# A change to a kernel

A Trainium2 kernel in Tile. Each change is traced through the code before it is run; then its result is given, and at the end why.

## The inputs

From the reference program:

~~~python
D_MODEL = 1024
BATCH = 1
SEQ = 256
DEPTH = 2
N_HEADS = 8
HEAD_DIM = 128
D_ATTN = N_HEADS * HEAD_DIM
Q_BLOCK = 128
FORGET_BIAS = 2.0
D_RNN = D_MODEL
N_RNN_BLOCKS = 16
RNN_BLOCK = D_RNN // N_RNN_BLOCKS
CONV_WIDTH = 4
LRU_C = 8.0
D_FF = 2816
NORM_EPS = 1e-6
SPLIT_POINTS = (
    D_ATTN,
    2 * D_ATTN,
    3 * D_ATTN,
    3 * D_ATTN + N_HEADS,
    3 * D_ATTN + N_HEADS + D_RNN,
    3 * D_ATTN + N_HEADS + 2 * D_RNN,
    3 * D_ATTN + N_HEADS + 2 * D_RNN + D_MODEL,
)
N_IN = 3 * D_ATTN + N_HEADS + 2 * D_RNN + 2 * D_MODEL
kernel_name = "fox_rglru_macaron_hybrid"
_drawn_inputs = setup_inputs
def setup_inputs(seed: int = 0) -> dict:
    key = jax.random.key(seed)
    ks = jax.random.split(key, 24)
    L, D, F = DEPTH, D_MODEL, D_FF
    nrm = lambda k, shape, fan_in: jax.random.normal(k, shape, jnp.float32) * (fan_in ** -0.5)
    gain = lambda k, shape: 1.0 + 0.02 * jax.random.normal(k, shape, jnp.float32)
    bias = lambda k, shape: 0.02 * jax.random.normal(k, shape, jnp.float32)
    x = jax.random.normal(ks[0], (BATCH, SEQ, D), jnp.float32)
    b_in = bias(ks[6], (L, N_IN))
    b_in = b_in.at[:, SPLIT_POINTS[2]:SPLIT_POINTS[3]].add(FORGET_BIAS)
    u = jax.random.uniform(ks[15], (L, D_RNN), jnp.float32, 0.9, 0.999)
    lru_lambda = jnp.log(u) - jnp.log1p(-u)
    return {
        "x": x,
        "ffn1_norm": gain(ks[1], (L, D)),
        "ffn1_w_gate": nrm(ks[2], (L, D, F), D),
        "ffn1_w_up": nrm(ks[3], (L, D, F), D),
        "ffn1_w_down": nrm(ks[4], (L, F, D), F),
        "mix_norm": gain(ks[5], (L, D)),
        "w_in": nrm(ks[7], (L, D, N_IN), D),
        "b_in": b_in,
        "q_norm": gain(ks[8], (L, HEAD_DIM)),
        "k_norm": gain(ks[9], (L, HEAD_DIM)),
        "conv_w": nrm(ks[10], (L, CONV_WIDTH, D_RNN), CONV_WIDTH),
        "conv_b": bias(ks[11], (L, D_RNN)),
        "lru_w_a": nrm(ks[12], (L, N_RNN_BLOCKS, RNN_BLOCK, RNN_BLOCK), RNN_BLOCK),
        "lru_b_a": bias(ks[13], (L, D_RNN)),
        "lru_w_x": nrm(ks[14], (L, N_RNN_BLOCKS, RNN_BLOCK, RNN_BLOCK), RNN_BLOCK),
        "lru_b_x": bias(ks[16], (L, D_RNN)),
        "lru_lambda": lru_lambda,
        "w_o_attn": nrm(ks[17], (L, D_ATTN, D), D_ATTN),
        "w_o_rnn": nrm(ks[18], (L, D_RNN, D), D_RNN),
        "w_out": nrm(ks[19], (L, D, D), D),
        "ffn2_norm": gain(ks[20], (L, D)),
        "ffn2_w_gate": nrm(ks[21], (L, D, F), D),
        "ffn2_w_up": nrm(ks[22], (L, D, F), D),
        "ffn2_w_down": nrm(ks[23], (L, F, D), F),
    }
def setup_inputs(seed=0):
    import zlib
    import numpy as np
    out = dict(_drawn_inputs(seed))
    spreads = {}
    factors = {'ffn1_norm': 4.309,
     'mix_norm': 4.306,
     'q_norm': 8.0,
     'k_norm': 8.0,
     'conv_b': 2.833,
     'lru_b_a': 8.0,
     'lru_b_x': 8.0,
     'ffn2_norm': 5.256}
    for name, (base, spread) in spreads.items():
        noise = np.random.default_rng([zlib.crc32(name.encode()), seed]).standard_normal(out[name].shape)
        drawn = base * np.exp(spread * noise) if base else spread * noise
        out[name] = __import__('jax').numpy.asarray(drawn.astype(out[name].dtype))
    for name, factor in factors.items():
        out[name] = (out[name] * factor).astype(out[name].dtype)
    return out
~~~

## The kernel

This version passes the check below. Parts that the changes do not touch are left out, as marked.

~~~python
import heapq
import math
import numpy as np
import concourse.bass as bass
import concourse.bacc as bacc
import concourse.tile as tile
from concourse import mybir
from concourse.bass_utils import run_bass_kernel_spmd
F32 = mybir.dt.float32
F32R = mybir.dt.float32r
AF = mybir.ActivationFunctionType
ALU = mybir.AluOpType
AX = mybir.AxisListType
L, S, D, F, H, HD = 2, 256, 1024, 2816, 8, 128
NG = F // 256
EPS = 1e-6
N_IN = 7176
OFF = {"q": 0, "k": 1024, "v": 2048, "f": 3072, "xr": 3080, "gr": 4104, "gA": 5128, "gR": 6152}
# ... lines 19 to 26 stand in the diff
    __slots__ = ("half", "fn", "done")
    def __init__(self, half, fn, done=()):
        self.half, self.fn, self.done = half, fn, list(done)
class Trunk:
    def __init__(self, ctx, tc, ws, x, xT, prm, wf, wbd, b_in, out):
        self.tc, self.nc = tc, tc.nc
        self.ws, self.x_in, self.xT_in, self.prm, self.wf, self.wbd, self.b_in, self.out = (
            ws, x, xT, prm, wf, wbd, b_in, out)
        pool = lambda name, **k: ctx.enter_context(tc.tile_pool(name=name, **k))
        self.const = pool("const", bufs=1)
        self.sb = pool("sb", bufs=1)
        self.ps = pool("ps", bufs=1, space=bass.MemoryType.PSUM)
# ... lines 39 to 94 stand in the diff
    def run(self):
        steps = self.steps
        first, last = {}, {}
# ... lines 98 to 113 stand in the diff
                    self.load_piece(loaded)
                    loaded += 1
                self.split_half(j)
            self.resume_due(s)
# ... lines 118 to 125 stand in the diff
        self.xl = self.t([128, 8, 256], "xl", 1, F32R)
    def rstd(self, ss, n, mean_of):
        r = self.t([128, 8], "rst", 12)[:, :n]
        self.nc.vector.tensor_scalar(r, ss, 1.0 / mean_of, EPS, op0=ALU.mult, op1=ALU.add)
# ... lines 130 to 142 stand in the diff
        cols = slice(t * 128, (t + 1) * 128)
# ... lines 144 to 194 stand in the diff
                                pattern=[[1, 128]], channel_multiplier=-1)
        ones = c.tile([128, 128], F32, name="ones")
        nc.gpsimd.memset(ones, 1.0)
        self.tri = c.tile([128, 128], F32R, name="tri_r")
# ... lines 199 to 206 stand in the diff
        nc.vector.tensor_scalar(sp, lam, -1.0, 0.0, op0=ALU.mult, op1=ALU.max)
# ... lines 208 to 215 stand in the diff
        tmp = lambda: self.t([128, 16], "tiny", 8)[:, :n].rearrange("p (a b) -> p a b", a=shape[1])
        a, e, d, s, z, q = (tmp() for _ in range(6))
        nc.vector.scalar_tensor_tensor(a, y, -1.0, y, op0=ALU.mult, op1=ALU.max)
        nc.scalar.activation(e, a, AF.Exp, scale=-1.0)
        nc.vector.tensor_scalar(d, e, 2.0, None, op0=ALU.add)
# ... lines 221 to 223 left out
        nc.vector.tensor_scalar(q, z, 1.0 / 15, None, op0=ALU.mult)
        for j in range(6, 0, -1):
            nc.vector.scalar_tensor_tensor(q, q, 1.0 / (2 * j + 1), z, op0=ALU.add, op1=ALU.mult)
        nc.vector.scalar_tensor_tensor(q, q, 1.0, s, op0=ALU.add, op1=ALU.mult)
        nc.vector.tensor_scalar(q, q, 2.0, None, op0=ALU.mult)
# ... lines 229 to 235 stand in the diff
            banks = {}
            def step(h, t):
                def fn(wh, wl):
                    if h == 0:
                        banks[t] = self.gu()
                    for kk in range(2):
# ... lines 242 to 270 stand in the diff
                down_steps([g - 1])
        down_steps([NG - 2, NG - 1])
    def glu(self, g, t, banks, st):
        nc = self.nc
        bank, r = banks[t], self.r[t]
# ... lines 276 to 296 stand in the diff
            if last:
                nc.sync.dma_start(out=self.out[t, :, w], in_=self.x[:, t, w])
        if last:
            return
        yield 2
        nl, nxt = (l, "mix") if name == "ffn1" else (l + 1, "ffn1")
# ... lines 303 to 316 stand in the diff
                    if h == 0:
                        banks[t] = self.gu()
                    for kk in range(2):
                        k, w = 2 * h + kk, slice(kk * 512, (kk + 1) * 512)
                        self.mm3(banks[t], *lhs(k, t), wh[:, w], wl[:, w], k == 0, k == 7)
                return Step(j + h, fn, [done(t, banks)] if h == 3 else [])
            order = [(h, t) for t in range(2) for h in range(4)] if tfirst else [(h, t) for h in range(4) for t in range(2)]
# ... lines 324 to 333 stand in the diff
        m_lhs = lambda k, t: (M["mh"][:, k, c(t)], M["ml"][:, k, c(t)])
        for n in range(2):
            group(y_lhs, lambda t, b, n=n: self.on_ya(M, n, t, b))
        for n in range(2):
# ... lines 338 to 380 stand in the diff
        mm(pt[:, 8:16], self.ones, fh[:, 0], start=True, stop=False)
        mm(pt[:, 8:16], self.ones, fl[:, 0], start=False, stop=False)
        mm(pt[:, 8:16], self.tri, fh[:, 1], start=False, stop=False)
        mm(pt[:, 8:16], self.tri, fl[:, 1], start=False, stop=True)
        nc.vector.tensor_copy(self.cpad[:, 0:16], pt[:, 0:16])
# ... lines 386 to 448 stand in the diff
        qh, ql, kh, kl = M["q", 0, n], M["q", 1, n], M["k", 0, n], M["k", 1, n]
        cb, cc = M["cb"], M["c"]
        dp = self.t([128, 384], "dp", 2)
        nc.vector.tensor_scalar(dp[:, 0:128], cb[:, 0, h], cc[:, h:h + 1], None, op0=ALU.subtract)
        nc.vector.tensor_scalar(dp[:, 128:384].rearrange("p (a b) -> p a b", a=2), cb[:, :, h], cc[:, 8 + h:9 + h], None,
                                op0=ALU.subtract)
# ... lines 455 to 461 stand in the diff
        nm = self.t([128, 2], "nm", 3)
        sm = self.t([128, 2], "sm", 3)
        blocks = (slice(0, 128), slice(128, 384))
        for i, b in enumerate(blocks):
# ... lines 466 to 621 stand in the diff
        self.transpose_x(t, n, M["p"][:, P_G["ffn2"]:P_G["ffn2"] + 8])
        if n == 1:
# ... lines 624 to 630 stand in the diff
            self.ffn(l, "ffn2")
# ... lines 632 to 634 left out
def _ffn_pieces(wg, wu, wd):
    gu = np.concatenate([wg.reshape(D, NG, 256), wu.reshape(D, NG, 256)], axis=2)
    gu = gu.reshape(2, 4, 128, NG, 512).transpose(3, 0, 2, 1, 4).reshape(NG, 2, 128, 2048)
    dn = wd.reshape(NG, 2, 128, D).transpose(0, 2, 1, 3).reshape(NG, 128, 2048)
    out = []
    for g in range(NG):
        out.append(gu[g])
        if 1 <= g < NG - 1:
            out.append(dn[g - 1:g])
    out.append(dn[NG - 2:])
    return out
def _weights(a):
    out = []
    for l in range(L):
        out += _ffn_pieces(a["ffn1_w_gate"][l], a["ffn1_w_up"][l], a["ffn1_w_down"][l])
        for nm, n in PROJ:
            out.append(_block(a["w_in"][l][:, OFF[nm]:OFF[nm] + 1024], n))
        for nm in ("w_o_attn", "w_o_rnn", "w_out"):
            out += [_block(a[nm][l], n) for n in range(2)]
        out += _ffn_pieces(a["ffn2_w_gate"][l], a["ffn2_w_up"][l], a["ffn2_w_down"][l])
# ... lines 655 to 665 stand in the diff
    for g, nm in enumerate(("lru_w_a", "lru_w_x")):
        w = a[nm].reshape(L, 2, 4, 2, 64, 64)
        for i in range(2):
            out[:, :, i, :, :, g, i, :] = w[:, :, :, i].transpose(0, 1, 3, 2, 4)
    return out.reshape(L, 2, 128, 4, 2, 128)
def kernel(**inputs):
    from contextlib import ExitStack
    a = {k: np.asarray(v) for k, v in inputs.items()}
    x = a["x"].reshape(S, D)
    arrays = {
        "ws": _weights(a),
        "x": x.reshape(2, 128, D),
        "xT": x.reshape(S, 8, 128).transpose(2, 1, 0),
        "prm": _params(a),
        "wf": a["w_in"][:, :, OFF["f"]:OFF["f"] + 8].reshape(L, 8, 128, 8).transpose(0, 2, 1, 3),
        "wbd": _block_diagonal(a),
        "b_in": a["b_in"],
# ... lines 683 to 685 left out
    args = [nc.dram_tensor(k, v.shape, mybir.dt.from_np(v.dtype), kind="ExternalInput").ap() for k, v in arrays.items()]
    out = nc.dram_tensor("out", (2, 128, D), F32, kind="ExternalOutput").ap()
# ... lines 688 to 690 left out
    return r.results[0]["out"].reshape(1, S, D)
~~~

## The check

Each version is built for the chip and then run in the instruction-level simulator with its race detector on. The run must end, and the outputs must be finite and agree with the reference within bounds. A version can fail by a data race, a semaphore race, a deadlock, NaN or inf, wrong values, a read of memory that it has not written, or a refusal by the build. The simulator fills memory that was never written with NaN and refuses most reads of bytes that still belong to an earlier tile. Tile gives a tile its slot at its first write; tiles of one tag take their slots in the order in which the code first writes them, while other ready work may be reordered; a deadlock over slots is found when the kernel is built.

## Change 1, to the kernel above

~~~diff
--- before.py
+++ after.py
@@ -19,8 +19,9 @@
 PROJ = [("xr", 0), ("xr", 1), ("q", 0), ("k", 0), ("v", 0), ("q", 1), ("k", 1), ("v", 1),
         ("gr", 0), ("gr", 1), ("gA", 0), ("gA", 1), ("gR", 0), ("gR", 1)]
 P_G = {"ffn1": 0, "mix": 8, "ffn2": 16}
-P_QN, P_KN, P_CW, P_CB, P_BA, P_BX, P_LAM, P_BXR, P_BGR, NP_ = 24, 25, 26, 58, 66, 74, 82, 90, 98, 106
+P_QN, P_KN, P_CW, P_CB, P_BA, P_BX, P_LAM, NP_ = 24, 25, 26, 58, 66, 74, 82, 90
 LEAD = 5
+WARM = 12
 def f32(ap):
     return ap.bitcast(F32)
 class Step:
@@ -39,56 +40,63 @@
         self.dram = pool("dram", bufs=1, space=bass.MemoryType.DRAM)
         ctx.enter_context(tc.manual_schedule())
         self.steps, self.heap, self.seq = [], [], 0
-        self.n_pieces = 0
+        self.n_pieces = self.n_gu = self.n_tmp = 0
         self.now = 0
-        self.hl = {}
+        self.hl, self.r, self.lo_on_pool = {}, {}, set()
     def t(self, shape, tag, bufs, dt=F32):
         return self.sb.tile(shape, dt, tag=tag, name=tag, bufs=bufs)
-    def acc(self):
-        return self.ps.tile([128, 512], F32, tag="acc", name="acc", bufs=4)
+    def slot(self, n, shape, dt=F32):
+        tl = self.t([128, 1036], f"R{n}", 1, dt)[:, :math.prod(shape)]
+        if len(shape) == 1:
+            return tl
+        names = "abcd"[:len(shape)]
+        return tl.rearrange(f"p ({' '.join(names)}) -> p {' '.join(names)}", **dict(zip(names, shape)))
+    def bank(self, b):
+        return self.ps.tile([128, 512], F32, tag=f"B{b}", name=f"B{b}", bufs=1)
     def gu(self):
-        return self.ps.tile([128, 512], F32, tag="gu", name="gu", bufs=3)
-    def tp(self):
-        return self.ps.tile([128, 512], F32, tag="T", name="T", bufs=1)
-    def rn(self, shape, dt=F32):
-        return self.t(shape, "rn", 8, dt)
-    def s2(self, shape, dt=F32):
-        return self.t(shape, "s2", 4, dt)
+        self.n_gu += 1
+        return self.bank(4 + self.n_gu % 3)
+    def tmp(self):
+        self.n_tmp += 1
+        return self.bank((7, 0, 1, 2, 3)[self.n_tmp % 5])
+    def s2(self, shape):
+        return self.t(shape, "s2", 4)
     def mm3(self, out, ah, al, bh, bl, start, stop):
         mm = self.nc.tensor.matmul
         mm(out, ah, bh, start=start, stop=False)
         mm(out, ah, bl, start=False, stop=False)
         mm(out, al, bh, start=False, stop=stop)
-    def split(self, hi, lo, src):
+    def split(self, hi, lo, src, pool=False):
         self.nc.scalar.copy(hi, src)
-        self.nc.vector.tensor_sub(lo, src, f32(hi))
+        (self.nc.gpsimd if pool else self.nc.vector).tensor_sub(lo, src, f32(hi))
+    def advance(self, gen):
+        try:
+            n = next(gen)
+        except StopIteration:
+            return
+        self.spawn(gen, self.now + n)
     def spawn(self, gen, at):
         self.seq += 1
         heapq.heappush(self.heap, (at, self.seq, gen))
+    def until(self, step):
+        return max(1, step - self.now)
     def resume_due(self, s):
         while self.heap and self.heap[0][0] <= s:
             at, _, gen = heapq.heappop(self.heap)
-            self.now = max(at, s) if s < 10 ** 9 else at
-            try:
-                n = next(gen)
-            except StopIteration:
-                continue
-            self.spawn(gen, self.now + n)
+            self.now = min(at, s) if s >= 10 ** 9 else s
+            self.advance(gen)
     def piece(self):
         self.n_pieces += 1
         return 2 * (self.n_pieces - 1)
-    def load_piece(self, p):
-        raw = self.t([128, 2048], "wr", 3)
-        self.raw[p] = raw
-        if p == 0:
-            for h in range(2):
-                self.nc.sync.dma_start(out=raw[:, h * 1024:(h + 1) * 1024], in_=self.ws[p, :, h * 1024:(h + 1) * 1024])
-        else:
-            self.nc.sync.dma_start(out=raw, in_=self.ws[p])
+    def load_piece(self, p, h=None):
+        if p not in self.raw:
+            self.raw[p] = self.t([128, 2048], "wr", 3)
+        w = slice(0, 2048) if h is None else slice(h * 1024, (h + 1) * 1024)
+        self.nc.sync.dma_start(out=self.raw[p][:, w], in_=self.ws[p, :, w])
     def split_half(self, j):
         hi = self.t([128, 1024], "wh", 4, F32R)
         lo = self.t([128, 1024], "wl", 4, F32R)
-        self.split(hi, lo, self.raw[j // 2][:, (j % 2) * 1024:(j % 2 + 1) * 1024])
+        self.split(hi, lo, self.raw[j // 2][:, (j % 2) * 1024:(j % 2 + 1) * 1024], j in self.lo_on_pool)
         self.hl[j] = (hi, lo)
         if j % 2:
             del self.raw[j // 2]
@@ -98,16 +106,14 @@
         for s, st in enumerate(steps):
             first.setdefault(st.half, s)
             last[st.half] = s
-        n_half = 2 * self.n_pieces
         at = {}
         prev = 0
-        for j in range(n_half):
+        for j in range(2 * self.n_pieces):
             e = max(first[j] - LEAD, prev, last[j - 4] + 1 if j >= 4 else 0)
             assert e <= first[j], (j, e, first[j])
             at.setdefault(e, []).append(j)
             prev = e
-        self.raw = {}
-        loaded = 0
+        loaded = 2
         for s, st in enumerate(steps):
             for j in at.get(s, ()):
                 while loaded < self.n_pieces and loaded <= j // 2 + 2:
@@ -118,8 +124,9 @@
             st.fn(*self.hl[st.half])
             if last[st.half] == s:
                 del self.hl[st.half]
+            self.now = s
             for gen in st.done:
-                self.spawn(gen, s + 1)
+                self.advance(gen)
         self.resume_due(10 ** 9)
     def new_xT(self):
         self.xh = self.t([128, 8, 256], "xh", 1, F32R)
@@ -130,13 +137,13 @@
         self.nc.gpsimd.tensor_tensor(r, r, self.mhalf[:, :n], op=ALU.pow)
         return r
     def stats(self, t):
-        junk = self.t([128, 1024], "junk", 1)
+        junk = self.slot(0, [1024])
         ss = self.t([128, 1], "ss", 4)
         self.nc.scalar.activation(junk, self.x[:, t], AF.Square, accum_out=ss)
         self.r[t] = self.rstd(ss, 1, D)
     def transpose_x(self, t, n, g):
         nc = self.nc
-        pt = self.acc()
+        pt = self.tmp()
         for j in range(4):
             nc.tensor.transpose(pt[:, j * 128:(j + 1) * 128], self.x[:, t, n * 512 + j * 128:n * 512 + (j + 1) * 128],
                                 self.ident)
@@ -144,51 +151,73 @@
         for j in range(4):
             k = n * 4 + j
             nc.scalar.activation(self.xh[:, k, cols], pt[:, j * 128:(j + 1) * 128], AF.Copy, scale=g[:, k:k + 1])
-        for j in range(4):
-            k = n * 4 + j
             nc.vector.scalar_tensor_tensor(self.xl[:, k, cols], pt[:, j * 128:(j + 1) * 128], g[:, k:k + 1],
                                            f32(self.xh[:, k, cols]), op0=ALU.mult, op1=ALU.subtract)
-    def transpose4(self, src, hi, lo, scale=None):
-        nc = self.nc
-        pt = self.tp()
+    def transpose4(self, src):
+        pt = self.tmp()
         for j in range(4):
-            nc.tensor.transpose(pt[:, j * 128:(j + 1) * 128], src[:, j * 128:(j + 1) * 128], self.ident)
-        p3 = pt.rearrange("p (a b) -> p a b", a=4)
-        if scale is None:
-            nc.scalar.copy(hi, p3)
-            nc.vector.tensor_sub(lo, p3, f32(hi))
-        else:
-            nc.scalar.activation(hi, p3, AF.Copy, scale=scale)
-            nc.vector.scalar_tensor_tensor(lo, p3, scale, f32(hi), op0=ALU.mult, op1=ALU.subtract)
+            self.nc.tensor.transpose(pt[:, j * 128:(j + 1) * 128], src[:, j * 128:(j + 1) * 128], self.ident)
+        return pt.rearrange("p (a b) -> p a b", a=4)
     def setup(self):
         nc, c = self.nc, self.const
+        self.cpad = c.tile([128, 128], F32, name="cpad")
+        nc.vector.memset(self.cpad, 0.0)
         self.prm_sb = c.tile([128, L, NP_], F32, name="prm")
-        xraw = [self.rn([128, 4, 256]) for _ in range(2)]
-        nc.scalar.dma_start(out=xraw[0], in_=self.xT_in[:, 0:4])
         nc.scalar.dma_start(out=self.prm_sb, in_=self.prm)
-        nc.scalar.dma_start(out=xraw[1], in_=self.xT_in[:, 4:8])
-        self.x = c.tile([128, 2, D], F32, name="x")
-        for t in range(2):
-            nc.gpsimd.dma_start(out=self.x[:, t], in_=self.x_in[t])
-        self.r = {}
+        self.raw = {}
+        xraw = [self.slot(i, [4, 256]) for i in range(2)]
+        nc.sync.dma_start(out=xraw[0][:, 0:2], in_=self.xT_in[:, 0:2])
+        self.load_piece(0, 0)
+        nc.sync.dma_start(out=xraw[0][:, 2:4], in_=self.xT_in[:, 2:4])
+        self.load_piece(0, 1)
+        nc.sync.dma_start(out=xraw[1], in_=self.xT_in[:, 4:8])
+        self.load_piece(1, 0)
+        self.load_piece(1, 1)
+        warm = self.bank(7)
+        for _ in range(WARM):
+            nc.tensor.matmul(warm[:, 0:128], self.cpad, self.cpad, start=True, stop=True)
         self.ident = c.tile([128, 128], F32, name="ident")
         nc.gpsimd.memset(self.ident, 1.0)
         nc.gpsimd.affine_select(out=self.ident, in_=self.ident, compare_op=ALU.is_equal, fill=0.0, base=0,
                                 pattern=[[-1, 128]], channel_multiplier=1)
+        self.one = c.tile([128, 2], F32, name="one")
+        nc.vector.memset(self.one, 1.0)
         self.mhalf = c.tile([128, 8], F32, name="mhalf")
         nc.vector.memset(self.mhalf, -0.5)
         self.new_xT()
         g = self.prm_sb[:, 0, P_G["ffn1"]:P_G["ffn1"] + 8]
-        for k in range(8):
-            xk = xraw[k // 4][:, k % 4]
-            nc.scalar.activation(self.xh[:, k], xk, AF.Copy, scale=g[:, k:k + 1])
-            nc.vector.scalar_tensor_tensor(self.xl[:, k], xk, g[:, k:k + 1], f32(self.xh[:, k]),
-                                           op0=ALU.mult, op1=ALU.subtract)
-    def setup2(self):
+        xsq = [self.slot(2 + i, [4, 256]) for i in range(2)]
+        def gains(ks):
+            for k in ks:
+                xk = xraw[k // 4][:, k % 4]
+                nc.scalar.activation(self.xh[:, k], xk, AF.Copy, scale=g[:, k:k + 1])
+                nc.vector.scalar_tensor_tensor(self.xl[:, k], xk, g[:, k:k + 1], f32(self.xh[:, k]),
+                                               op0=ALU.mult, op1=ALU.subtract)
+            a, b = xraw[ks[0] // 4], xsq[ks[0] // 4]
+            w = slice(ks[0] % 4, ks[-1] % 4 + 1)
+            nc.gpsimd.tensor_mul(b[:, w], a[:, w], a[:, w])
+        gains((0, 1))
+        def rest():
+            for ks in ((2, 3), (4, 5), (6, 7)):
+                gains(ks)
+                yield 1
+            self.x = c.tile([128, 2, D], F32, name="x")
+            for t in range(2):
+                nc.sync.dma_start(out=self.x[:, t], in_=self.x_in[t])
+            yield self.until(6)
+            pt = self.bank(7)
+            for t in range(2):
+                for k in range(8):
+                    nc.tensor.matmul(pt[:, 2 * t:2 * t + 2], xsq[k // 4][:, k % 4, t * 128:(t + 1) * 128], self.one,
+                                     start=k == 0, stop=k == 7)
+            r = self.rstd(pt[:, 0:4], 4, D)
+            for t in range(2):
+                self.r[t] = r[:, 2 * t:2 * t + 1]
+            yield self.until(14)
+            self.constants()
+        self.spawn(rest(), 0)
+    def constants(self):
         nc, c = self.nc, self.const
-        for t in range(2):
-            self.stats(t)
-        yield 8
         tri = c.tile([128, 128], F32, name="tri")
         nc.gpsimd.memset(tri, 1.0)
         nc.gpsimd.affine_select(out=tri, in_=tri, compare_op=ALU.is_ge, fill=0.0, base=0,
@@ -199,8 +228,8 @@
         self.ones = c.tile([128, 128], F32R, name="ones_r")
         nc.vector.tensor_copy(self.tri, tri)
         nc.vector.tensor_copy(self.ones, ones)
-        self.cpad = c.tile([128, 128], F32, name="cpad")
-        nc.vector.memset(self.cpad, 0.0)
+        self.hb = c.tile([128, L, 16], F32, name="hb")
+        nc.vector.tensor_scalar(self.hb, self.prm_sb[:, :, P_BA:P_BA + 16], 0.5, None, op0=ALU.mult)
         lam = self.prm_sb[:, :, P_LAM:P_LAM + 8]
         sp = c.tile([128, L, 8], F32, name="sp")
         lp = self.log1pexp(lam, [128, L, 8])
@@ -208,8 +237,8 @@
         nc.vector.tensor_add(sp, sp, lp)
         self.sp_pos = c.tile([128, L, 8], F32, name="sp_pos")
         self.sp_neg = c.tile([128, L, 8], F32, name="sp_neg")
-        nc.vector.tensor_scalar(self.sp_pos, sp, 8.0, None, op0=ALU.mult)
-        nc.vector.tensor_scalar(self.sp_neg, sp, -8.0, None, op0=ALU.mult)
+        nc.vector.tensor_scalar(self.sp_pos, sp, 4.0, None, op0=ALU.mult)
+        nc.vector.tensor_scalar(self.sp_neg, sp, -4.0, None, op0=ALU.mult)
     def log1pexp(self, y, shape):
         nc = self.nc
         n = math.prod(shape[1:])
@@ -229,7 +258,7 @@
         return q
     def ffn(self, l, name):
         st = {}
-        groups = [None] * NG
+        final = name == "ffn2" and l == L - 1
         def gu_steps(g):
             j = self.piece()
             self.piece()
@@ -242,29 +271,34 @@
                         k, c, w = 2 * h + kk, slice(t * 128, (t + 1) * 128), slice(kk * 512, (kk + 1) * 512)
                         self.mm3(banks[t], self.xh[:, k, c], self.xl[:, k, c], wh[:, w], wl[:, w], k == 0, k == 7)
                 return Step(j + h, fn, [self.glu(g, t, banks, st)] if h == 3 else [])
-            order = [(h, t) for t in range(2) for h in range(4)] if g == 0 else [(h, t) for h in range(4) for t in range(2)]
+            tfirst = (g == 0 and self.steps) or g == NG - 1
+            order = [(h, t) for t in range(2) for h in range(4)] if tfirst else [(h, t) for h in range(4) for t in range(2)]
             self.steps += [step(h, t) for h, t in order]
         def down_steps(gs):
             halves = []
             for g in gs:
                 j = self.piece()
                 halves += [(g, kk, j + kk) for kk in range(2)]
-            def step(g, kk, j, t):
+            def step(g, kk, j, t, ns=(0, 1)):
+                end = g == NG - 1 and kk == 1
                 def fn(wh, wl):
                     if g == 0 and kk == 0 and t == 0:
                         for i in range(4):
-                            st["acc", i // 2, i % 2] = self.acc()
+                            st["acc", i // 2, i % 2] = self.bank(i)
                     hT = st["hT", g]
                     c = slice(t * 128, (t + 1) * 128)
-                    for n in range(2):
+                    for n in ns:
                         w = slice(n * 512, (n + 1) * 512)
                         self.mm3(st["acc", t, n], hT[:, 0, kk, c], hT[:, 1, kk, c], wh[:, w], wl[:, w],
-                                 g == 0 and kk == 0, g == NG - 1 and kk == 1)
-                return Step(j, fn, [self.ffn_end(l, name, t, st)] if g == NG - 1 and kk == 1 else [])
-            if len(gs) > 1:
+                                 g == 0 and kk == 0, end)
+                return Step(j, fn, [self.ffn_end(l, name, t, st, ns)] if end else [])
+            if len(gs) == 1:
+                self.steps += [step(*h, t) for h in halves for t in range(2)]
+            elif final:
+                self.steps += [step(*h, 0) for h in halves]
+                self.steps += [step(*h, 1, (n,)) for n in range(2) for h in halves]
+            else:
                 self.steps += [step(*h, t) for t in range(2) for h in halves]
-            else:
-                self.steps += [step(*h, t) for h in halves for t in range(2)]
         for g in range(NG):
             gu_steps(g)
             if 1 <= g < NG - 1:
@@ -276,21 +310,21 @@
         sh = self.s2([128, 2, 256])
         nc.scalar.activation(sh[:, 0], bank[:, 0:256], AF.Silu, scale=r)
         nc.vector.scalar_tensor_tensor(sh[:, 1], bank[:, 256:512], r, sh[:, 0], op0=ALU.mult, op1=ALU.mult)
-        yield 2
+        yield 3 if t == 0 or g == NG - 1 else 4
         if t == 0:
-            st["hT", g] = self.rn([128, 2, 2, 256], F32R)
+            st["hT", g] = self.slot(5 + g % 4, [2, 2, 256], F32R)
         hT = st["hT", g]
-        pt = self.tp()
+        pt = self.bank(7)
         for kk in range(2):
             nc.tensor.transpose(pt[:, kk * 128:(kk + 1) * 128], sh[:, 1, kk * 128:(kk + 1) * 128], self.ident)
         p3 = pt[:, 0:256].rearrange("p (a b) -> p a b", a=2)
         c = slice(t * 128, (t + 1) * 128)
         nc.scalar.copy(hT[:, 0, :, c], p3)
         nc.vector.tensor_sub(hT[:, 1, :, c], p3, f32(hT[:, 0, :, c]))
-    def ffn_end(self, l, name, t, st):
+    def ffn_end(self, l, name, t, st, ns):
         nc = self.nc
         last = name == "ffn2" and l == L - 1
-        for n in range(2):
+        for n in ns:
             w = slice(n * 512, (n + 1) * 512)
             nc.vector.scalar_tensor_tensor(self.x[:, t, w], st["acc", t, n], 0.5, self.x[:, t, w],
                                            op0=ALU.mult, op1=ALU.add)
@@ -303,14 +337,17 @@
         g = self.prm_sb[:, nl, P_G[nxt]:P_G[nxt] + 8]
         if t == 0:
             self.new_xT()
+            self.n_tmp = -1
         for n in range(2):
             self.transpose_x(t, n, g)
         self.stats(t)
     def mix(self, l):
-        M = {"l": l, "p": self.prm_sb[:, l]}
+        base = len(self.steps)
+        M = {"l": l, "p": self.prm_sb[:, l], "base": base}
         def group(lhs, done, tfirst=False):
             j = self.piece()
             self.piece()
+            self.lo_on_pool.add(j + 3)
             banks = {}
             def step(h, t):
                 def fn(wh, wl):
@@ -324,10 +361,9 @@
             self.steps += [step(h, t) for h, t in order]
         c = lambda t: slice(t * 128, (t + 1) * 128)
         x_lhs = lambda k, t: (self.xh[:, k, c(t)], self.xl[:, k, c(t)])
-        base = len(self.steps)
         for i, (nm, n) in enumerate(PROJ):
-            fn = getattr(self, "on_" + nm)
-            group(x_lhs, lambda t, b, fn=fn, n=n: fn(M, n, t, b), tfirst=i == 0)
+            group(x_lhs, lambda t, b, i=i: self.projected(M, i, t, b), tfirst=i == 0)
+        self.spawn(self.prefetch(M), base - 14)
         self.spawn(self.forget(M), base + 8)
         y_lhs = lambda k, t: (M["yh"][:, k, c(t)], M["yl"][:, k, c(t)])
         r_lhs = lambda k, t: (M["yr", 0, k // 4][:, k % 4, c(t)], M["yr", 1, k // 4][:, k % 4, c(t)])
@@ -338,43 +374,62 @@
             group(r_lhs, lambda t, b, n=n: self.on_yr(M, n, t, b), tfirst=n == 1)
         for n in range(2):
             group(m_lhs, lambda t, b, n=n: self.on_out(M, n, t, b), tfirst=True)
-    def bias_row(self, M, nm, n):
-        key = ("b", nm, n)
-        if key not in M:
-            M[key] = self.t([128, 512], "bias", 3)
-            o = M["l"] * N_IN + OFF[nm] + n * 512
-            self.nc.gpsimd.dma_start(out=M[key], in_=bass.AP(tensor=self.b_in.tensor, offset=self.b_in.offset + o,
+    def bias_row(self, M, i):
+        if i >= len(PROJ):
+            return
+        nm, n = PROJ[i]
+        M["bias", i] = self.t([128, 512], "bias", 4)
+        o = M["l"] * N_IN + OFF[nm] + n * 512
+        self.nc.sync.dma_start(out=M["bias", i], in_=bass.AP(tensor=self.b_in.tensor, offset=self.b_in.offset + o,
                                                              ap=[[0, 128], [1, 512]]))
-        return M[key]
-    def affine(self, M, nm, n, t, bank, out):
-        self.nc.vector.scalar_tensor_tensor(out, bank, self.r[t], self.bias_row(M, nm, n), op0=ALU.mult, op1=ALU.add)
+    def prefetch(self, M):
+        l, dma = M["l"], self.nc.sync.dma_start
+        M["wf"] = self.t([128, 8, 8], "wf", 1)
+        dma(out=M["wf"], in_=self.wf[l])
+        M["bf"] = self.t([128, 8], "bf", 1)
+        dma(out=M["bf"], in_=bass.AP(tensor=self.b_in.tensor, offset=self.b_in.offset + l * N_IN + OFF["f"],
+                                     ap=[[0, 128], [1, 8]]))
+        yield 2
+        for i in range(4):
+            self.bias_row(M, i)
+            yield 2
+        for n in range(2):
+            M["wbd", n] = self.slot((2, 9)[n], [4, 2, 128])
+            dma(out=M["wbd", n], in_=self.wbd[l, n])
+            yield 2
+        wfh, wfl = self.t([128, 8, 8], "wfh", 1, F32R), self.t([128, 8, 8], "wfl", 1, F32R)
+        self.split(wfh, wfl, M["wf"])
+        M["wfh"], M["wfl"] = wfh, wfl
+    def projected(self, M, i, t, banks):
+        nm, n = PROJ[i]
+        if nm in ("gA", "gR"):
+            if t == 0:
+                M[nm, n] = self.slot({"gA": (3, 4), "gR": (2, 9)}[nm][n], [2, 512])
+            out = M[nm, n][:, t]
+        else:
+            out = self.s2([128, 512])
+        self.nc.vector.scalar_tensor_tensor(out, banks[t], self.r[t], M["bias", i], op0=ALU.mult, op1=ALU.add)
+        if t == 1:
+            self.bias_row(M, i + 4)
+        return (yield from getattr(self, "on_" + nm)(M, nm, n, t, out))
     def forget(self, M):
-        nc, l = self.nc, M["l"]
-        wf = self.t([128, 8, 8], "wf", 1)
-        nc.gpsimd.dma_start(out=wf, in_=self.wf[l])
-        bf = self.t([128, 8], "bf", 1)
-        nc.gpsimd.dma_start(out=bf, in_=bass.AP(tensor=self.b_in.tensor, offset=self.b_in.offset + l * N_IN + OFF["f"],
-                                                ap=[[0, 128], [1, 8]]))
-        wfh, wfl = self.t([128, 8, 8], "wfh", 1, F32R), self.t([128, 8, 8], "wfl", 1, F32R)
-        self.split(wfh, wfl, wf)
-        for nm, n in (("q", 0), ("k", 0), ("v", 0)):
-            self.bias_row(M, nm, n)
-        yield 3
-        pt = self.tp()
+        nc = self.nc
+        pt = self.tmp()
         for t in range(2):
             for k in range(8):
                 self.mm3(pt[:, t * 8:(t + 1) * 8], self.xh[:, k, t * 128:(t + 1) * 128], self.xl[:, k, t * 128:(t + 1) * 128],
-                         wfh[:, k], wfl[:, k], k == 0, k == 7)
+                         M["wfh"][:, k], M["wfl"][:, k], k == 0, k == 7)
         f = self.t([128, 2, 8], "f", 1)
         for t in range(2):
-            nc.vector.scalar_tensor_tensor(f[:, t], pt[:, t * 8:(t + 1) * 8], self.r[t], bf, op0=ALU.mult, op1=ALU.add)
+            nc.vector.scalar_tensor_tensor(f[:, t], pt[:, t * 8:(t + 1) * 8], self.r[t], M["bf"], op0=ALU.mult, op1=ALU.add)
+        yield 1
         lp = self.log1pexp(f, [128, 2, 8])
         nc.vector.tensor_scalar(f, f, 0.0, None, op0=ALU.min)
         nc.vector.tensor_sub(f, f, lp)
         fh, fl = self.t([128, 2, 8], "fh", 1, F32R), self.t([128, 2, 8], "fl", 1, F32R)
         self.split(fh, fl, f)
         yield 4
-        pt = self.tp()
+        pt = self.tmp()
         mm = nc.tensor.matmul
         mm(pt[:, 0:8], self.tri, fh[:, 0], start=True, stop=False)
         mm(pt[:, 0:8], self.tri, fl[:, 0], start=False, stop=True)
@@ -386,63 +441,60 @@
         M["c"] = self.t([128, 16], "c", 2)
         nc.vector.tensor_copy(M["c"], self.cpad[:, 0:16])
         yield 2
-        pt = self.tp()
+        pt = self.tmp()
         nc.tensor.transpose(pt[:, 0:128], self.cpad, self.ident)
         cT = self.t([16, 128], "cT", 1)
         nc.vector.tensor_copy(cT, pt[0:16, 0:128])
+        yield 1
         cd = self.dram.tile([16, 128], F32, tag="cd", name="cd", bufs=2)
         nc.gpsimd.dma_start(out=cd, in_=cT)
         cb = self.t([128, 2, 8, 128], "cb", 1)
         nc.gpsimd.dma_start(out=cb.rearrange("p t h s -> p (t h s)"),
                             in_=bass.AP(tensor=cd.tensor, offset=cd.offset, ap=[[0, 128], [1, 2048]]))
         M["cb"] = cb
-    def on_q(self, M, n, t, banks):
-        return self.qk(M, "q", n, t, banks)
-    def on_k(self, M, n, t, banks):
-        return self.qk(M, "k", n, t, banks)
-    def qk(self, M, nm, n, t, banks):
-        nc = self.nc
-        raw = self.s2([128, 512])
-        self.affine(M, nm, n, t, banks[t], raw)
+    def on_q(self, M, nm, n, t, raw):
+        return self.qk(M, nm, n, t, raw)
+    def on_k(self, M, nm, n, t, raw):
+        return self.qk(M, nm, n, t, raw)
+    def qk(self, M, nm, n, t, raw):
+        nc = self.nc
+        yield 1
         ss = self.t([128, 4], "ss4", 4)
         for h in range(4):
             junk = self.t([128, 128], "junk1", 2)
             nc.scalar.activation(junk, raw[:, h * 128:(h + 1) * 128], AF.Square, accum_out=ss[:, h:h + 1])
+        yield 2
         rs = self.rstd(ss, 4, HD)
-        M["rs", nm, n, t] = rs
+        yield 2
         if nm == "k":
             for h in range(4):
                 w = slice(h * 128, (h + 1) * 128)
                 nc.vector.tensor_scalar(raw[:, w], raw[:, w], rs[:, h:h + 1], None, op0=ALU.mult)
+            yield 2
         else:
             rq = self.t([128, 4], "rq", 8)
             nc.vector.tensor_scalar(rq, rs, HD ** -0.5, None, op0=ALU.mult)
             M["rq", n, t] = rq
-        yield 3 if nm == "k" else 2
+            if n == 1:
+                yield self.until(M["base"] + 53 + t)
         if t == 0:
             for i in range(2):
                 M[nm, i, n] = self.t([128, 4, 256], "qk", 4, F32R)
-        col = P_QN if nm == "q" else P_KN
+        g = M["p"][:, (P_QN if nm == "q" else P_KN):][:, 0:1]
         c = slice(t * 128, (t + 1) * 128)
-        self.transpose4(raw, M[nm, 0, n][:, :, c], M[nm, 1, n][:, :, c], scale=M["p"][:, col:col + 1])
+        hi, lo = M[nm, 0, n][:, :, c], M[nm, 1, n][:, :, c]
+        pt = self.transpose4(raw)
+        nc.scalar.activation(hi, pt, AF.Copy, scale=g)
+        nc.vector.scalar_tensor_tensor(lo, pt, g, f32(hi), op0=ALU.mult, op1=ALU.subtract)
         if nm == "k" and t == 1:
             for h in range(4):
-                self.spawn(self.head(M, 4 * n + h), self.now + 2 + 4 * h)
-            if n == 0:
-                for a in (("q", 1), ("k", 1)):
-                    self.bias_row(M, *a)
-        return
-    def on_v(self, M, n, t, banks):
-        nc = self.nc
-        raw = self.s2([128, 512])
-        self.affine(M, "v", n, t, banks[t], raw)
+                self.spawn(self.head(M, 4 * n + h), self.now + 1 + 4 * h)
+    def on_v(self, M, nm, n, t, raw):
         if t == 0:
             for i in range(2):
-                M["v", i, n] = self.t([128, 2, 512], "v", 4, F32R)
+                M["v", i, n] = self.slot(i, [2, 512], F32R) if n else self.t([128, 2, 512], "v", 2, F32R)
         self.split(M["v", 0, n][:, t], M["v", 1, n][:, t], raw)
-        if t == 1 and n == 0:
-            self.bias_row(M, "v", 1)
-        yield 0
+        yield 1
     def head(self, M, h):
         nc = self.nc
         n, hh = divmod(h, 4)
@@ -455,7 +507,8 @@
         diag = dp.rearrange("p (a b) -> p a b", a=3)[:, 0:3:2]
         nc.gpsimd.affine_select(out=diag, in_=diag, compare_op=ALU.is_ge, fill=1e38, base=0,
                                 pattern=[[0, 2], [-1, 128]], channel_multiplier=1)
-        pt = self.acc()
+        yield 2
+        pt = self.tmp()
         self.mm3(pt[:, 0:128], qh[:, hh, 0:128], ql[:, hh, 0:128], kh[:, hh, 0:128], kl[:, hh, 0:128], True, True)
         self.mm3(pt[:, 128:384], qh[:, hh, 128:256], ql[:, hh, 128:256], kh[:, hh], kl[:, hh], True, True)
         lg = self.t([128, 384], "lg", 2)
@@ -466,156 +519,146 @@
             nc.vector.scalar_tensor_tensor(lg[:, b], pt[:, b], M["rq", n, i][:, hh:hh + 1], dp[:, b],
                                            op0=ALU.mult, op1=ALU.subtract)
             nc.vector.tensor_reduce(nm[:, i:i + 1], lg[:, b], axis=AX.X, op=ALU.max, negate=True)
+        yield 1
         for i, b in enumerate(blocks):
             nc.scalar.activation(lg[:, b], lg[:, b], AF.Exp, bias=nm[:, i:i + 1], accum_out=sm[:, i:i + 1])
+        yield 1
         nc.vector.reciprocal(sm, sm)
         for i, b in enumerate(blocks):
             nc.vector.tensor_scalar(lg[:, b], lg[:, b], sm[:, i:i + 1], None, op0=ALU.mult)
-        yield 4
-        pt = self.acc()
+        yield 2
+        pt = self.tmp()
         for j in range(3):
             nc.tensor.transpose(pt[:, j * 128:(j + 1) * 128], lg[:, j * 128:(j + 1) * 128], self.ident)
         ph, pl = self.t([128, 384], "ph", 2, F32R), self.t([128, 384], "pl", 2, F32R)
         nc.scalar.copy(ph, pt[:, 0:384])
         nc.vector.tensor_sub(pl, pt[:, 0:384], f32(ph))
-        yield 3
+        yield 2
         vh, vl = M["v", 0, n], M["v", 1, n]
         w = slice(hh * 128, (hh + 1) * 128)
-        if h % 2 == 0:
-            M["ypt"] = self.acc()
-        o = M["ypt"][:, (h % 2) * 256:(h % 2 + 1) * 256]
+        o = self.tmp()
         mm = nc.tensor.matmul
         a = ((vh, ph), (vh, pl), (vl, ph))
         for i, (vv, pp) in enumerate(a):
-            mm(o, vv[:, 0, w], pp[:, 0:256], start=i == 0, stop=False)
+            mm(o[:, 0:256], vv[:, 0, w], pp[:, 0:256], start=i == 0, stop=False)
         for i, (vv, pp) in enumerate(a):
             mm(o[:, 128:256], vv[:, 1, w], pp[:, 256:384], start=False, stop=i == 2)
         if h == 0:
             M["yh"], M["yl"] = self.t([128, 8, 256], "yh", 1, F32R), self.t([128, 8, 256], "yl", 1, F32R)
-        if h % 2 == 1:
-            p3 = M["ypt"].rearrange("p (a b) -> p a b", a=2)
-            nc.scalar.copy(M["yh"][:, h - 1:h + 1], p3)
-            nc.vector.tensor_sub(M["yl"][:, h - 1:h + 1], p3, f32(M["yh"][:, h - 1:h + 1]))
-    def to_channels(self, n, t, bank, pair):
-        nc = self.nc
-        raw = self.s2([128, 512])
-        nc.scalar.activation(raw, bank, AF.Copy, scale=self.r[t])
-        yield 2
+        nc.scalar.copy(M["yh"][:, h], o[:, 0:256])
+        nc.vector.tensor_sub(M["yl"][:, h], o[:, 0:256], f32(M["yh"][:, h]))
+    def on_xr(self, M, nm, n, t, raw):
+        nc = self.nc
+        yield 3
         if t == 0:
-            pair += [self.acc(), self.acc()]
-        for j in range(4):
-            o = (j % 2) * 256 + t * 128
-            nc.tensor.transpose(pair[j // 2][:, o:o + 128], raw[:, j * 128:(j + 1) * 128], self.ident)
-    def on_xr(self, M, n, t, banks):
-        nc = self.nc
-        pair = M.setdefault(("xr", n), [])
-        yield from self.to_channels(n, t, banks[t], pair)
+            xp = M["xp", n] = self.slot((0, 7)[n], [4, 259])
+            nc.gpsimd.memset(xp[:, :, 0:3], 0.0)
+        xp = M["xp", n]
+        nc.scalar.copy(xp[:, :, 3 + t * 128:131 + t * 128], self.transpose4(raw))
         if t == 0:
             return
+        yield 2
         p, l = M["p"], M["l"]
-        xp = self.rn([128, 4, 259])
-        nc.gpsimd.memset(xp[:, :, 0:3], 0.0)
-        for j in range(4):
-            ct = 4 * n + j
-            nc.scalar.activation(xp[:, j, 3:259], pair[j // 2][:, (j % 2) * 256:(j % 2 + 1) * 256], AF.Identity,
-                                 bias=p[:, P_BXR + ct:P_BXR + ct + 1])
-        wr = self.rn([128, 4, 2, 128])
-        nc.gpsimd.dma_start(out=wr, in_=self.wbd[l, n])
-        yield 1
-        xc = self.rn([128, 4, 256])
+        xc = M["xc", n] = self.slot((1, 8)[n], [4, 256])
         cw = lambda ct, k: p[:, P_CW + 4 * ct + k:P_CW + 4 * ct + k + 1]
         for j in range(4):
             ct = 4 * n + j
             nc.scalar.activation(xc[:, j], xp[:, j, 0:256], AF.Identity, scale=cw(ct, 0), bias=p[:, P_CB + ct:P_CB + ct + 1])
+        yield 1
         for j in range(4):
             for k in range(1, 4):
                 nc.vector.scalar_tensor_tensor(xc[:, j], xp[:, j, k:k + 256], cw(4 * n + j, k), xc[:, j],
                                                op0=ALU.mult, op1=ALU.add)
-        yield 2
-        wh, wl = self.rn([128, 4, 2, 128], F32R), self.rn([128, 4, 2, 128], F32R)
-        self.split(wh, wl, wr)
-        yield 1
-        xh, xl = self.rn([128, 4, 256], F32R), self.rn([128, 4, 256], F32R)
-        self.split(xh, xl, xc)
-        yield 3
-        rt, it = self.rn([128, 4, 256]), self.rn([128, 4, 256])
+            yield 1
+        wh, wl = self.slot(3, [4, 2, 128], F32R), self.slot(4, [4, 2, 128], F32R)
+        self.split(wh, wl, M["wbd", n], pool=True)
+        yield 1
+        if n == 0:
+            xh, xl = self.slot(5, [4, 256], F32R), self.slot(6, [4, 256], F32R)
+        else:
+            xh, xl = (self.t([128, 8, 256], y, 1, F32R)[:, 0:4] for y in ("yh", "yl"))
+        self.split(xh, xl, xc, pool=True)
+        yield 4
+        rt, it = self.slot((0, 7)[n], [4, 256]), self.slot((2, 9)[n], [4, 256])
+        hb = lambda g, ct: self.hb[:, l, g * 8 + ct:g * 8 + ct + 1]
         for j in range(4):
             ct = 4 * n + j
-            pt = self.acc()
-            for g, (dst, b) in enumerate(((rt, P_BA), (it, P_BX))):
+            pt = self.tmp()
+            for g in range(2):
                 self.mm3(pt[:, g * 256:(g + 1) * 256], wh[:, j, g], wl[:, j, g], xh[:, j], xl[:, j], True, True)
-            for g, (dst, b) in enumerate(((rt, P_BA), (it, P_BX))):
-                nc.scalar.activation(dst[:, j], pt[:, g * 256:(g + 1) * 256], AF.Sigmoid, bias=p[:, b + ct:b + ct + 1])
-            if j % 2:
-                yield 1
-        nc.vector.tensor_mul(xc, it, xc)
-        a = self.rn([128, 4, 256])
+            for g, dst in enumerate((rt, it)):
+                nc.scalar.activation(dst[:, j], pt[:, g * 256:(g + 1) * 256], AF.Tanh, scale=0.5, bias=hb(g, ct))
+            yield 1
+        nc.vector.scalar_tensor_tensor(xc, it, 1.0, xc, op0=ALU.add, op1=ALU.mult)
+        a = M["a", n] = self.slot((5, 6)[n], [4, 256])
+        M["rt", n], M["it", n] = rt, it
+        sp = lambda s, ct: s[:, l, ct:ct + 1]
         for j in range(4):
             ct = 4 * n + j
-            nc.scalar.activation(a[:, j], rt[:, j], AF.Exp, scale=self.sp_neg[:, l, ct:ct + 1])
-            nc.scalar.activation(rt[:, j], rt[:, j], AF.Tanh, scale=self.sp_pos[:, l, ct:ct + 1])
+            nc.scalar.activation(a[:, j], rt[:, j], AF.Exp, scale=sp(self.sp_neg, ct), bias=sp(self.sp_neg, ct))
+        yield 1
+        for j in range(4):
+            ct = 4 * n + j
+            nc.scalar.activation(rt[:, j], rt[:, j], AF.Tanh, scale=sp(self.sp_pos, ct), bias=sp(self.sp_pos, ct))
         yield 2
         nc.scalar.activation(it, a, AF.Square)
+        yield 1
         nc.vector.scalar_tensor_tensor(rt, it, 1.0, rt, op0=ALU.add, op1=ALU.mult)
-        nc.scalar.activation(rt, rt, AF.Sqrt)
-        yield 1
-        nc.vector.tensor_mul(xc, rt, xc)
-        hs = self.rn([128, 4, 256])
-        for j in range(4):
-            nc.vector.tensor_tensor_scan(hs[:, j], a[:, j], xc[:, j], 0.0, op0=ALU.mult, op1=ALU.add)
-        M["hs", n] = hs
-    def on_gr(self, M, n, t, banks):
-        nc = self.nc
-        pair = M.setdefault(("gr", n), [])
-        yield from self.to_channels(n, t, banks[t], pair)
+        if n == 0:
+            return
+        yield 2
+        for i in range(2):
+            nc.scalar.activation(M["rt", i], M["rt", i], AF.Sqrt, scale=0.25)
+        for i in range(2):
+            yield 1
+            nc.vector.tensor_mul(M["xc", i], M["rt", i], M["xc", i])
+            hs = M["hs", i] = self.slot((2, 9)[i], [4, 256])
+            for j in range(4):
+                if j == 2:
+                    yield 1
+                nc.vector.tensor_tensor_scan(hs[:, j], M["a", i][:, j], M["xc", i][:, j], 0.0, op0=ALU.mult, op1=ALU.add)
+    def on_gr(self, M, nm, n, t, raw):
+        nc = self.nc
+        yield 3
+        if t == 0:
+            M["ge", n] = self.slot((3, 4)[n], [4, 256])
+        ge = M["ge", n]
+        nc.scalar.copy(ge[:, :, t * 128:(t + 1) * 128], self.transpose4(raw))
         if t == 0:
             return
-        ge = self.rn([128, 4, 256])
-        for j in range(4):
-            ct = 4 * n + j
-            nc.scalar.activation(ge[:, j], pair[j // 2][:, (j % 2) * 256:(j % 2 + 1) * 256], AF.Gelu_apprx_tanh,
-                                 bias=M["p"][:, P_BGR + ct:P_BGR + ct + 1])
-        yield 1
-        hs = M["hs", n]
-        nc.vector.tensor_mul(ge, ge, hs)
-        yield 1
-        for i in range(2):
-            M["yr", i, n] = self.t([128, 4, 256], "qk", 4, F32R)
-        self.split(M["yr", 0, n], M["yr", 1, n], ge)
-        if n == 0:
-            for a in (("gA", 0), ("gA", 1), ("gR", 0)):
-                self.bias_row(M, *a)
-    def on_gA(self, M, n, t, banks):
-        return self.gate(M, "gA", n, t, banks)
-    def on_gR(self, M, n, t, banks):
-        return self.gate(M, "gR", n, t, banks)
-    def gate(self, M, nm, n, t, banks):
-        if t == 0:
-            M["s" + nm, n] = self.rn([128, 2, 512])
-        g = M["s" + nm, n][:, t]
-        self.affine(M, nm, n, t, banks[t], g)
-        self.nc.scalar.activation(g, g, AF.Sigmoid)
-        if nm == "gA" and n == 0 and t == 1:
-            self.bias_row(M, "gR", 1)
-        yield 0
+        yield self.until(M["base"] + 86)
+        nc.scalar.activation(ge, ge, AF.Gelu_apprx_tanh)
+        yield 2
+        hi, lo = (self.slot(s, [4, 256], F32R) for s in ((5, 6), (7, 8))[n])
+        nc.gpsimd.tensor_mul(ge, ge, M["hs", n])
+        yield 3
+        M["yr", 0, n], M["yr", 1, n] = hi, lo
+        self.split(hi, lo, ge)
+    def gate(self, M, nm, n, t, g):
+        yield 1
+        self.nc.scalar.activation(g, g, AF.Tanh, scale=0.5)
+    on_gA = on_gR = gate
     def on_ya(self, M, n, t, banks):
-        g = M["sgA", n][:, t]
-        self.nc.vector.tensor_mul(g, banks[t], g)
-        yield 0
+        g = M["gA", n][:, t]
+        self.nc.vector.scalar_tensor_tensor(g, g, 1.0, banks[t], op0=ALU.add, op1=ALU.mult)
+        yield 1
     def on_yr(self, M, n, t, banks):
         nc = self.nc
-        m, g = M["sgA", n][:, t], M["sgR", n][:, t]
-        nc.vector.tensor_mul(g, banks[t], g)
+        m, g = M["gA", n][:, t], M["gR", n][:, t]
+        nc.vector.scalar_tensor_tensor(g, g, 1.0, banks[t], op0=ALU.add, op1=ALU.mult)
         nc.vector.tensor_add(m, m, g)
-        yield 2
+        yield 3 if t == 0 else 2
         if n == 0 and t == 0:
             M["mh"], M["ml"] = self.t([128, 8, 256], "yh", 1, F32R), self.t([128, 8, 256], "yl", 1, F32R)
         k, c = slice(4 * n, 4 * n + 4), slice(t * 128, (t + 1) * 128)
-        self.transpose4(m, M["mh"][:, k, c], M["ml"][:, k, c])
+        hi, lo = M["mh"][:, k, c], M["ml"][:, k, c]
+        pt = self.transpose4(m)
+        nc.scalar.copy(hi, pt)
+        nc.vector.tensor_sub(lo, pt, f32(hi))
     def on_out(self, M, n, t, banks):
         nc = self.nc
         w = slice(n * 512, (n + 1) * 512)
-        nc.vector.tensor_add(self.x[:, t, w], banks[t], self.x[:, t, w])
+        nc.vector.scalar_tensor_tensor(self.x[:, t, w], banks[t], 0.5, self.x[:, t, w], op0=ALU.mult, op1=ALU.add)
         yield 2
         if n == 0 and t == 0:
             self.new_xT()
@@ -624,7 +667,6 @@
             self.stats(t)
     def build(self):
         self.setup()
-        self.spawn(self.setup2(), 2)
         for l in range(L):
             self.ffn(l, "ffn1")
             self.mix(l)
@@ -655,11 +697,9 @@
     return np.concatenate(out, axis=0)
 def _params(a):
     col = lambda v: v.reshape(L, 8, 128).transpose(0, 2, 1)
-    b = a["b_in"]
     parts = [col(a["ffn1_norm"]), col(a["mix_norm"]), col(a["ffn2_norm"]), a["q_norm"][:, :, None], a["k_norm"][:, :, None],
              a["conv_w"].reshape(L, 4, 8, 128).transpose(0, 3, 2, 1).reshape(L, 128, 32), col(a["conv_b"]),
-             col(a["lru_b_a"]), col(a["lru_b_x"]), col(a["lru_lambda"]),
-             col(b[:, OFF["xr"]:OFF["xr"] + D]), col(b[:, OFF["gr"]:OFF["gr"] + D])]
+             col(a["lru_b_a"]), col(a["lru_b_x"]), col(a["lru_lambda"])]
     return np.concatenate(parts, axis=2).transpose(1, 0, 2)
 def _block_diagonal(a):
     out = np.zeros((L, 2, 2, 64, 4, 2, 2, 64), np.float32)
~~~

### Trace

1. The hunks in order.
- Parameters: P_BXR and P_BGR go, NP_ becomes 90, WARM is new.
- Allocation: the `acc`, `gu`, `tp` and `rn` rings become tags B0..B7 and R0..R9, each with `bufs=1`. `split` may use gpsimd. `advance` runs a done-generator at its own step.
- `load_piece` takes a half. `run` sets `self.now = s`.
- `stats`, `transpose_x` and `transpose4` use `slot(0)` and `tmp()`.
- `setup`: warm matmuls, gains in stages, sums of squares on PE, `constants` at step 14.
- `ffn`: hT in R5..R8, glu delays of 3 or 4, the final down steps split by n.
- `mix`: `prefetch`, `projected`, `bias_row`, `forget`, `qk`, `head`, `on_xr`, `on_gr`, gates, `on_ya`, `on_yr`, `on_out`, with new slots and yields.
- `_params`: two parts of 8 columns each dropped.

2. Setup: is everything written before it is read? Step order for the first group is h-major, because `self.steps` is empty. `gains((0, 1))` runs in `setup`; `rest` runs k=2,3 at step 0, k=4,5 at step 1 and k=6,7 at step 2. Steps 2, 4 and 6 are the first to read those k. `yield self.until(6)` from step 3 gives 3, so `self.r[t]` is set by `resume_due(6)`, before the step-6 glu reads it. `cpad` is zeroed before the warm matmuls. `raw` pieces 0 and 1 match `loaded = 2`. This closes.

3. Arithmetic. The sigmoid becomes (1+tanh(x/2))/2. `hb` is half of the two bias parts (66..81). `sp_neg` at -4 as scale and bias gives exp(-8·sp·sigmoid). `xc` carries a factor 2, which `scale=0.25` inside the Sqrt removes. Gates carry a factor 2, which 0.5 in `on_out` removes. The xr bias is added before the zero-padded convolution. No value fault appears.

4. PSUM banks. Every `tmp()` bank is written and read inside one resumption of a generator. At ffn_end `n_tmp = -1`, so t=0 takes banks 7 and 0 and t=1 takes banks 1 and 2. Banks 0 and 1 hold acc(0,0) and acc(0,1), already read; bank 2 is acc(1,0), read by ffn_end t=1 two steps before. The next acc tiles come 16 steps into ffn2, after the on_out transposes. Clean. The Trainium skill's PSUM page says a start clears bits of a bank, not its data; the groups sharing a bank here complete one after another, so no partial sum is lost.

5. Step numbers in mix, relative to base. Each group has 8 steps. Group 0 is t-first and done at 3 and 7; group i is h-major, done at 8i+6 (t=0) and 8i+7 (t=1). A done-generator runs after its step's matmuls; a yield of n resumes it before step s+n's matmuls.

6. Tag "qk", 4 buffers. k0 t=1 transposes at 38, so heads 0..3 start at 39, 43, 47 and 51 and read q and k two steps later, head 3 at 53. q1 t=0 first writes new tiles at `base + 53`. Which comes first at 53? Both also resume at 51; head 3 was spawned at 38 with the lower seq, so it goes first and keeps the lower seq at 53. The order is right, by one place in the heap.

7. R slots in `on_xr`. n=0: xp (R0) at 6, xc (R1) at 12, taps 13..16, wh/wl (R3/R4) at 17, xh/xl (R5/R6) at 18, matmuls 22..25, a (R5) at 26. n=1: xp (R7) at 17, xc (R8) at 20, taps 21..24, wh/wl at 25. Does n=1 overwrite R3/R4 before n=0's j=3 matmul at 25? n=0 was spawned for 22 at step 18, n=1 at step 21, so n=0 pops first on 22, 23, 24 and 25. Correct order. n=1 then uses "yh"/"yl" from 26 to 33; head 0 takes them at 47. hs go to R2 at 41 and R9 at 43, after `it` is last read at 30 and 38.

8. v n=1 takes R0 and R1 at 62: rt0 is last read at 41, xc0 at 42. Head 7 starts at 75 and reads v1 last at 83. Nothing collides.

9. `on_gr`, groups 8 and 9. gr0: t=0 done at 70, and `M["ge", n] = self.slot((3, 4)[n], [4, 256])` puts ge0 in R3 at 73; t=1 done at 71, copied at 74. Then `yield self.until(M["base"] + 86)`: Gelu at 86, `yield 2`, `nc.gpsimd.tensor_mul(ge, ge, M["hs", n])` at 88, `yield 3`, `self.split(hi, lo, ge)` at 91. So ge0 in R3 and ge1 in R4 (from 81) are accessed until 91.

10. Who takes R3 next? `projected` for gA: `self.slot({"gA": (3, 4), "gR": (2, 9)}[nm][n], [2, 512])`. gA0 is PROJ index 10, so t=0 is done at 86. There `scalar_tensor_tensor(out, banks[t], ...)` on vector makes the first write of a new R3 tile, right after Gelu at 86 and before the gpsimd multiply at 88 and the split at 91. R3 has `bufs=1`. The new tile's first write must wait for release of ge0, which needs all its accessors, including the vector `tensor_sub(lo, src, f32(hi))` at 91. That sub stands behind the waiting write in the vector order.

11. Could something dissolve this cycle? ge0 and gA0 share the tag R3, so no second buffer exists. A scheduler free to move the ge work ahead of the blocked write would escape, since the multiply and split do not need gA0. But the kernel enters `tc.manual_schedule()`, whose name points to written order, and the deferrals in steps 6 and 7 are arranged for written order. gA1 takes R4 at 94, after 91, so only R3 collides.

12. Remaining slots. gR0 (R2) at 102 and gR1 (R9) at 110 follow the hs reads at 88. yr in R5..R8 at 91 follows a0, a1, rt1 and xc1, last read by 44. mh takes "yh" at 137, after group 15 ends at 127. Bias tiles rotate only after the t=1 read. s2 never holds more than four. These hold.

13. Weighing: one fault stands, the R3 tile of gA0 written at 86 while ge0 lives until 91. In written order it blocks in both layers, and a deadlock over slots is reported at the build, before any value is computed. The residual doubt is whether the scheduler may hoist the ge work. The forecast is a deadlock.

Verdict before the run: it deadlocks (chance of passing: 13 in 100).

### Result

The version deadlocked.

~~~text
DeadlockException: Deadlock detected!
Tile R3_3299 (needed by I-3300, InstTensorScalarPtr from kernel.py::411) is waiting for a slot of tag 'R3' (without tag= or offset=, a tile's tag is its name) of pool 'sb' (bufs=1); all of that tag's slots are held by R3_3053.
Tile wr_3346 (needed by I-3347, InstDMACopy from kernel.py::95) is waiting for a slot of tag 'wr' (without tag= or offset=, a tile's tag is its name) of pool 'sb' (bufs=3); all of that tag's slots are held by wr_3181, wr_3254, wr_3301.
Tile B5_3333 (needed by I-3334, InstMatmult from kernel.py::66) is waiting for a slot of tag 'B5' (without tag= or offset=, a tile's tag is its name) of pool 'ps' (bufs=1); all of that tag's slots are held by B5_3209.
If the tiles on a line above must be live at the same time, raise bufs= for their tag or give some of them another tag.
  line 728, in kernel: with tile.TileContext(nc) as tc, ExitStack() as ctx:
~~~

## Trying a fix

Step 10 found it: `R3_3299` is the gA0 tile, first written at 86, and `R3_3053` is ge0, live until 91. The `wr` and `B5` waits follow. gA0 needs a free slot; R1 is free once head 7 reads v1 at 83.

~~~diff
--- before.py
+++ after.py
@@ -405,5 +405,5 @@
         if nm in ("gA", "gR"):
             if t == 0:
-                M[nm, n] = self.slot({"gA": (3, 4), "gR": (2, 9)}[nm][n], [2, 512])
+                M[nm, n] = self.slot({"gA": (1, 4), "gR": (2, 9)}[nm][n], [2, 512])
             out = M[nm, n][:, t]
         else:
~~~

R1's preceding tile, the low part of v1, is last read at 83, so the gA0 write at 86 waits only for work already issued. R1's next user is xc0 of the next layer, after gA0's last transpose near 137. `stats` uses R0, and gA1 meets R4 at 94, after ge1 ends at 91. No slot is added, so the space total stays. The remaining risk is a fault in later steps that the build never reached. Chance of passing: 84 in 100.

The patched version passed the check.

The run confirms that one changed slot number, R1 for R3 in gA0, is enough for the check, and no second fault showed; the patched version was not run on a chip. The patch cures the fault: it gives up no overlap and no part of the change, and adds only gA0's wait for v1's reads, issued three steps earlier. By the printed steps R0 was free as well.

## Why change 1 failed

Two tiles of one tag with `bufs=1` cannot be live together: the later one's first write waits for every accessor of the earlier one, and under `tc.manual_schedule()` an accessor placed behind that write on the same engine never comes. The buffer count stands in `slot`, and the message names the tile that waits and the tile that holds the slot; that the last accesses of `ge0` are written behind the waiting write follows from the printed code. Before the change both tiles came from the eight-buffer `rn` ring, and `on_gr` had no wait until `base + 86`.

On a chip. The build stops while the instructions are being ordered, so no program exists and nothing reaches a chip.

The trace in hindsight. The forecast was right. Steps 9 and 10 decided it, and both hold. Recounting confirms 53 for q1 with head 3 ahead of it, 25 for the R3/R4 handover in `on_xr`, 83 for head 7's last v read, and 94 for gA1 in R4, so only R3 collides in that pair. Step 5 is too wide: `tfirst` also makes group 17 (the second `on_yr` group) and groups 18 and 19 (`on_out`) t-first, so their t=0 is done at 8i+3; no slot count above depends on it. Step 11 rested on a guess from the name `tc.manual_schedule()` that the `ge` work would not be hoisted; the result bears the guess out. Step 13's "blocks in both layers" was not tested, because the build stopped at its first deadlock. The patched version passed, as the slot counts of steps 7, 8 and 12 led one to expect.

To carry over. When a change gives tiles fixed single-buffer tags and delays some of their readers with yields, list for each tag the step of the old tile's last access and the step of the next tile's first write. Check that the first comes before the second in written order.
